# A change to a kernel

A Trainium2 kernel in raw Bass. Each change is traced through the code before it is run; then its result is given, and at the end why.

## The inputs

From the reference program:

~~~python
D_MODEL = 1024
BATCH = 1
SEQ = 1024
DEPTH = 1
HEAD_A = 64
N_HEADS_A = 8
C_A = N_HEADS_A * HEAD_A
R_DECAY = 64
R_ICLR = 64
R_VRES = 32
GN_EPS = HEAD_A * 1e-5
C_B = 512
CONV_W = 3
C_C = 512
POOL_WINDOWS = (2, 4, 8, 16)
N_POOL_GROUPS = 4
G_C = C_C // N_POOL_GROUPS
N_BRANCH = 3
BRANCH_W = 512
NORM_EPS = 1e-6
N_RWKV_IN = 4 * C_A + R_DECAY + R_ICLR
N_CONV_IN = 4 * C_B
N_POOL_IN = 2 * C_C
N_GATE_IN = N_BRANCH * D_MODEL
N_IN = N_RWKV_IN + N_CONV_IN + N_POOL_IN + N_GATE_IN
HEAD_DIM = 64
ATTN_HEADS = 8
ATTN_KV_HEADS = 2
ATTN_GROUP = ATTN_HEADS // ATTN_KV_HEADS
RET_HEADS = 8
ATTN_WIDTH = ATTN_HEADS * HEAD_DIM
KV_WIDTH = ATTN_KV_HEADS * HEAD_DIM
RET_WIDTH = RET_HEADS * HEAD_DIM
MIX_WIDTH = ATTN_WIDTH + RET_WIDTH
IN_PROJ = ATTN_WIDTH + 2 * KV_WIDTH + 4 * RET_WIDTH
WINDOW = 128
BLOCK = 128
RET_CHUNK = 128
ROPE_THETA = 10000.0
D_FF = -(-8 * D_MODEL // (3 * 256)) * 256
EPS = 1e-6
NEG_INF = -1e30
_drawn_inputs = setup_inputs
def setup_inputs(seed=0):
    out = dict(first_inputs(seed))
    for name, value in second_inputs(seed + 1).items():
        if name != "x":
            out[name + "_2"] = value
    return out
def setup_inputs(seed=0):
    import zlib
    import numpy as np
    out = dict(_drawn_inputs(seed))
    spreads = {}
    factors = {'rwkv_w_up': 8.0,
     'rwkv_a0': 3.438,
     'rwkv_gn_b': 6.503,
     'attn_norm_w_2': 4.329,
     'q_norm_w_2': 8.0,
     'k_norm_w_2': 8.0,
     'attn_sink_2': 8.0,
     'ret_norm_w_2': 8.0,
     'ffn_norm_w_2': 5.326}
    for name, (base, spread) in spreads.items():
        noise = np.random.default_rng([zlib.crc32(name.encode()), seed]).standard_normal(out[name].shape)
        drawn = base * np.exp(spread * noise) if base else spread * noise
        out[name] = __import__('jax').numpy.asarray(drawn.astype(out[name].dtype))
    for name, factor in factors.items():
        out[name] = (out[name] * factor).astype(out[name].dtype)
    return out
~~~

## The kernel

This version passes the check below. Parts that the changes do not touch are left out, as marked.

~~~python
from contextlib import ExitStack
import numpy as np
import concourse.bass as bass
from concourse import mybir
F32 = mybir.dt.float32
F32R = mybir.dt.float32r
ALU = mybir.AluOpType
ACT = mybir.ActivationFunctionType
AX_X = mybir.AxisListType.X
P = 128
D = 1024
S = 1024
HS = 512
KT = D // P
HOP = 130.0
SLACK = 0.0
EPS = 1e-6
GN_EPS = 64 * 1e-5
T_R, T_K, T_V, T_Z, T_WA = 0, 4, 8, 12, 16
T_CB, T_CC, T_CU, T_CZ = 17, 21, 25, 29
T_PU, T_PZ, T_G = 33, 37, 41
NT_IN = 65
NT_IN2 = 22
NF = 22
V_PRE, V_POST, V_ATT, V_FFN, V_MU = 0, 8, 16, 24, 32
V_KK, V_KA, V_RK, V_A0, V_GW, V_GB = 49, 53, 57, 61, 65, 69
V_CONV, V_PS, V_RET, V_QN, V_KN = 73, 85, 89, 93, 94
V_IN = 95
V_KA2, V_KA1, V_A0H, V_PSH = 95, 99, 103, 107
V_RETH = 111
V_ALL = 116
C_ID, C_TRI, C_MASK, C_BO, C_HS, C_ONE, C_INV, C_PW = 0, 128, 258, 386, 514, 516, 518, 582
C_ALL = 590
def constants():
    c = np.zeros((P, C_ALL), np.float32)
    c[:, C_ID:C_ID + P] = np.eye(P)
    s = np.arange(P)
    tri = np.zeros((P, 2, 65), np.float32)
    for q in range(2):
        for e in range(65):
            tri[(s // 64 == q) & (s % 64 < e), q, e] = -0.5 * np.exp(-0.5)
    c[:, C_TRI:C_TRI + 130] = tri.reshape(P, 130)
    t = np.arange(64)
    m = np.zeros((2, 64, 2, 64), np.float32)
    m[:, :, 0, :] = (t[:, None] < t[None, :])[None]
    m[:, :, 1, :] = (t[:, None] <= t[None, :])[None]
    c[:, C_MASK:C_MASK + P] = m.reshape(P, P)
    c[:, C_BO:C_BO + P] = (s[:, None] // 64 == s[None, :] // 64)
    c[:, C_HS:C_HS + 2] = (s[:, None] // 64 == np.arange(2)[None, :])
    c[:, C_ONE:C_ONE + 2] = 1.0
    for i in range(4):
        c[:, C_INV + 16 * i:C_INV + 16 * (i + 1)] = 1.0 / np.minimum(np.arange(16) + 1, 2 << i)
    c[:, C_PW:C_PW + 8] = -0.5
    return c
def cols(ap):
    return int(np.prod(ap.shape[1:]))
def in_psum(*aps):
    return any("PSUM" in str(x.space).upper() for x in aps if hasattr(x, "space"))
def tensor_tensor(out, in0, in1, op):
    return lambda e: e.tensor_tensor(out, in0, in1, op), (68 + 1.04 * cols(out), 148 + (165 if op == ALU.pow else 2.12) * cols(out))
def tensor_scalar(out, in0, s1, s2, op0, op1=None):
    if op1 is None:
        return lambda e: e.tensor_scalar(out, in0, s1, s2, op0), (68 + 1.04 * cols(out), 60 + 1.05 * cols(out))
    return lambda e: e.tensor_scalar(out, in0, s1, s2, op0, op1), (68 + 1.04 * cols(out), 60 + 1.05 * cols(out))
def scalar_tensor_tensor(out, in0, scalar, in1, op0, op1):
    return (lambda e: e.scalar_tensor_tensor(out=out, in0=in0, scalar=scalar, in1=in1, op0=op0, op1=op1),
            (128 + 1.04 * cols(out), 0))
def tensor_tensor_reduce(out, *args):
    return lambda e: e.tensor_tensor_reduce(out, *args), (78 + 1.04 * cols(out), 0)
def tensor_reduce(out, in_, axis, op):
    return lambda e: e.tensor_reduce(out, in_, axis, op), (68 + 1.04 * cols(in_), 0)
def tensor_copy(out, in_):
    return lambda e: e.tensor_copy(out, in_), (68 + 0.52 * cols(out), 60 + 3.4 * cols(out))
def reciprocal(out, in_):
    return lambda e: e.reciprocal(out, in_), (68 + 6.3 * cols(out), 0)
def memset(out, value):
    return lambda e: e.memset(out, value), (68 + 0.52 * cols(out), 60 + cols(out))
def activation(out, in_, func, **kw):
    return lambda e: e.activation(out, in_, func, **kw), (120 + 0.84 * cols(out), 0)
def matmul(out, lhsT, rhs, **kw):
    if lhsT.dtype == F32R:
        t = max(0.417 * cols(rhs), 59 if cols(lhsT) <= 64 else 107)
    else:
        t = max(1.667 * cols(rhs), 107 if cols(lhsT) <= 64 else 214)
    return lambda e: e.matmul(out, lhsT, rhs, **kw), (t + 3, 0)
def transpose(out, in_, ident=None):
    if ident is None:
        return lambda e: e.transpose(out, in_), (68 + 1.04 * cols(out), 0)
    return lambda e: e.transpose(out, in_, ident), (109, 0)
def dma_start(out, in_):
    return lambda e: e.dma_start(out, in_), (500, 0)
class Lane:
    def __init__(self, sem, used, times, head, which=0):
        self.sem = sem
        self.used = used
        self.times = times
        self.head = head or self
        self.which = which
        self.count = 0
        self.code = []
        self.passed = {}
        self.clock = 0.0
    def due(self, tokens):
        t = 0.0
        for x in tokens:
            if x is None:
                continue
            if isinstance(x, list):
                t = max(t, self.due(x))
            else:
                t = max(t, self.times[id(x[0]), x[1]])
        return t
    def wait(self, *tokens):
        for t in tokens:
            if t is None:
                continue
            if isinstance(t, list):
                self.wait(*t)
                continue
            sem, value = t
            if self.passed.get(id(sem), 0) < value:
                self.passed[id(sem)] = value
                self.code.append((None, sem, value))
    def spend(self, op, tokens):
        self.clock = max(self.clock, self.due(tokens) + HOP) + op[1][self.which]
    def do(self, op, *tokens):
        self.wait(*tokens)
        self.spend(op, tokens)
        self.count += 1
        self.code.append((op[0], self.sem, 1))
        self.times[id(self.sem), self.count] = self.clock
        return (self.sem, self.count)
    def quiet(self, op, *tokens):
        self.wait(*tokens)
        self.spend(op, tokens)
        self.code.append((op[0], None, 0))
    def dma(self, slot, out, in_, *tokens):
        self.wait(*tokens)
        op = dma_start(out, in_)
        self.spend(op, tokens)
        self.used[id(slot)] = slot
        slot.n += 16
        self.code.append((op[0], slot.sem, 16))
        self.times[id(slot.sem), slot.n] = self.clock + 2000 + int(np.prod(out.shape)) * 4 / 200
        return (slot.sem, slot.n)
    def early(self, tokens):
        return self.due(tokens) + HOP > max(self.clock, self.head.clock) + SLACK
    def at(self, op, *tokens):
        while self.early(tokens):
            yield
        return self.do(op, *tokens)
    def dma_at(self, slot, out, in_, *tokens):
        while self.early(tokens):
            yield
        return self.dma(slot, out, in_, *tokens)
    def play(self, e):
        for fn, sem, value in self.code:
            if fn is None:
                e.wait_ge(sem, value)
            elif sem is None:
                fn(e)
            else:
                fn(e).then_inc(sem, value)
class Slot:
    def __init__(self, t, sem=None):
        self.t = t
        self.sem = sem
        self.n = 0
        self.home = None
        self.after = []
    def done(self, *tokens):
        self.after = list(tokens)
        if self.home is not None:
            self.home.free.append(self)
class Ring:
    def __init__(self, slots):
        self.free = []
        self.add(slots)
    def add(self, slots):
        for s in slots:
            s.home = self
            self.free.append(s)
    def take(self):
        while not self.free:
            yield
        return self.free.pop(0)
def pause(n):
    for _ in range(n):
        yield
def build(nc, io, scratch="Internal"):
    ctx = ExitStack()
    def sem(name):
        return ctx.enter_context(nc.semaphore(name))
    used = {}
    times = {}
    pe = Lane(sem("pe"), used, times, None)
    act = Lane(sem("act"), used, times, pe)
    dve = Lane(sem("dve"), used, times, pe)
    pool = Lane(sem("pool"), used, times, pe, 1)
    sp = Lane(sem("sp"), used, times, pe)
    for x in (pe, act, dve, pool):
        times[id(x.sem), 0] = 0.0
    mem = {"at": 16512}
    def sb(name, shape, dt=F32):
        n = int(np.prod(shape[1:])) * 4
        t = nc.alloc_sbuf_tensor_at(name, list(shape), dt, offset=mem["at"])
        mem["at"] += (n + 31) // 32 * 32
        assert mem["at"] <= 229344, (name, mem["at"])
        return t
    def ring(name, n, shape, dt=F32, dma=False):
        return Ring([Slot(sb(f"{name}{i}", shape, dt), sem(f"{name}{i}s") if dma else None) for i in range(n)])
    def dram(name, shape):
        return nc.dram_tensor(name, shape, F32, kind=scratch).ap()
    banks = [ctx.enter_context(nc.psum_tensor(f"bank{i}", [P, 512], F32)) for i in range(8)]
    ps_main = Ring([Slot(b) for b in banks[0:2]])
    ps_side = Ring([Slot(b) for b in banks[2:5]])
    ps_z = [Slot(b) for b in banks[5:8]]
    def now():
        return [(x.sem, x.count) for x in (pe, act, dve, pool)]
    mixd = dram("mixd", [16, P, S])
    yd = dram("yd", [12, P, S])
    gd = dram("gd", [24, P, S])
    x1d = dram("x1d", [KT, P, S])
    md = dram("md", [KT, P, S])
    d1 = dram("d1", [8, 2, 16, 32, 32])
    d2 = dram("d2", [8, 2, 16, 32, 32])
    vec = sb("vec", [P, V_ALL])
    cst = sb("cst", [P, C_ALL])
    const_at = mem["at"]
    wup = sb("wup", [65, HS])
    aup = sb("aup", [P, HS])
    poolw = sb("poolw", [P, 4, P])
    xn = [[sb(f"xn{h}{x}", [P, KT, HS], F32R) for x in "hl"] for h in range(2)]
    phase_base = mem["at"]
    ident = cst[:, C_ID:C_ID + P]
    raw = ring("raw", 2, [P, 1024], dma=True)
    whl = Ring([Slot((sb(f"wh{i}", [P, 1024], F32R), sb(f"wl{i}", [P, 1024], F32R))) for i in range(2)])
    cslot = Slot(None, sem("cs"))
    units = {}
    def loader(plan, landed):
        for key, src in plan:
            r = yield from raw.take()
            landed[key] = (r, (yield from sp.dma_at(r, r.t[:, :], src, r.after)))
            yield
    def splitter(plan, landed):
        for key, src in plan:
            while key not in landed:
                yield
            w = yield from whl.take()
            r, tok = landed.pop(key)
            hi, lo = w.t
            a = yield from act.at(activation(hi[:, :], r.t[:, :], ACT.Copy), tok, w.after)
            b = (yield from pool.at(tensor_tensor(
                lo[:, :], r.t[:, :], hi[:, :].bitcast(F32), ALU.subtract), tok, a, w.after))
            r.done(a, b)
            units[key] = (w, [a, b])
            yield
    def weight(key):
        while key not in units:
            yield
        return units.pop(key)
    def gemm(bank, waits, terms):
        n = len(terms)
        out = bank
        for i, (ah, al, bh, bl, w) in enumerate(terms):
            pe.quiet(matmul(out, ah, bh, start=(i == 0), stop=False), waits if i == 0 else None, w)
            pe.quiet(matmul(out, ah, bl, start=False, stop=False))
            if i < n - 1:
                pe.quiet(matmul(out, al, bh, start=False, stop=False))
            else:
                tok = pe.do(matmul(out, al, bh, start=False, stop=True))
            yield
        return tok
    t_c = [sp.dma(cslot, vec[:, 0:V_IN], io["vec"])]
    t_x = []
    xs = sb("xs", [P, KT, S])
    xsl = [Slot(None, sem(f"xs{h}")) for h in range(2)]
    for h in range(2):
        for q in range(2):
            t = sp.dma(xsl[h], xs[:, 4 * q:4 * q + 4, HS * h:HS * h + HS],
                       io["x"][4 * q:4 * q + 4, :, HS * h:HS * h + HS].rearrange("k p s -> p k s"))
        t_x.append(t)
        if h == 0:
            t_c = sp.dma(cslot, cst[:, :], io["cst"])
            t_c = sp.dma(cslot, wup[:, :], io["wup"])
            t_c = sp.dma(cslot, aup[64:128, :], io["aup"])
            t_c = sp.dma(cslot, poolw[:, :, :], io["pool_w"].rearrange("g c d -> c g d"))
    sq = sb("sq", [P, KT, HS])
    acc = sb("acc", [P, HS])
    msq = sb("msq", [P, 4])
    rst = sb("rst", [P, 4])
    def rstd(acct, tk, msqt, rstt):
        b = yield from ps_side.take()
        for j in range(4):
            t = (yield from pe.at(matmul(b.t[:, j:j + 1], acct[:, P * j:P * j + P], cst[:, C_ONE:C_ONE + 1],
                             start=True, stop=True), tk, b.after, t_c))
        yield
        t = yield from dve.at(tensor_scalar(msqt[:, :], b.t[:, 0:4], 1.0 / D, EPS, ALU.mult, ALU.add), t)
        b.done(t)
        t = yield from pool.at(tensor_tensor(rstt[:, :], msqt[:, :], cst[:, C_PW:C_PW + 4], ALU.pow), t)
        yield
        b = yield from ps_side.take()
        for j in range(4):
            t = (yield from pe.at(matmul(b.t[:, P * j:P * j + P], rstt[:, j:j + 1].to_broadcast([P, P]), ident,
                             start=True, stop=True), t, b.after))
        yield
        return b, t
    def norm(h, src, t_src, w0, dst, buf, t_free):
        sqt, acct, msqt, rstt, nrm = buf
        tk = None
        for k in range(KT):
            a = yield from act.at(activation(sqt[:, k, :], src(k), ACT.Square), t_src(k), t_free)
            if k == 1:
                tk = yield from dve.at(tensor_tensor(acct[:, :], sqt[:, 0, :], sqt[:, 1, :], ALU.add), a, t_free)
            elif k > 1:
                tk = yield from dve.at(tensor_tensor(acct[:, :], acct[:, :], sqt[:, k, :], ALU.add), a, tk)
            yield
# ... lines 318 to 337 left out
    def drive(main):
        while True:
            queued = len(pe.code)
            try:
                next(main)
            except StopIteration:
                return
            for s in list(streams):
                try:
                    next(s)
                except StopIteration:
                    streams.remove(s)
            if len(pe.code) == queued:
                pe.clock += 100.0
    xtok = [None, None]
    def start():
        for h in range(2):
            xtok[h] = yield from norm(
                h, lambda k, h=h: xs[:, k, HS * h:HS * h + HS], lambda k, h=h: t_x[h], V_PRE, xn[h],
                (sq, acc, msq, rst, sq), [None] if h == 0 else [(pe.sem, pe.count), (act.sem, act.count), (pool.sem, pool.count)])
# ... lines 358 to 373 left out
        s.after = [pool.do(memset(s.t[:, 0:16], 0.0), t_start)] + t_start
# ... lines 375 to 378 left out
    def in_group(n, h, w, wt):
        b = yield from ps_main.take()
        hi, lo = w.t
        tok = yield from gemm(b.t[:, :], b.after, [
            (hi[:, P * k:P * k + P], lo[:, P * k:P * k + P], xn[h][0][:, k, :], xn[h][1][:, k, :],
             [wt, xtok[h][k]]) for k in range(KT)])
        return b, tok
    def store(slot, dst, src, *tokens):
        t = sp.dma(slot, dst, src, *tokens)
        slot.done(t)
        return t
# ... lines 390 to 450 left out
    def silu_tiles(n, w, wt, sz):
        for h in range(2):
            b, t = yield from in_group(n, h, w, wt)
            v = sz.t[:, 16 + HS * h:16 + HS * h + HS]
            ta = act.do(activation(v, b.t[:, :], ACT.Tanh, scale=0.5), t, sz.after)
            td = dve.do(scalar_tensor_tensor(out=v, in0=v, scalar=1.0, in1=b.t[:, :],
                                                                   op0=ALU.add, op1=ALU.mult), ta)
            b.done(td)
        w.done(t)
        return td
    def pool_tiles(i):
# ... lines 462 to 471 left out
        for m in range(i + 1):
# ... lines 473 to 477 left out
            yield
        o = s2 if a is s1 else s1
        iv = cst[:, C_INV + 16 * i:C_INV + 16 * i + 16]
        t1 = dve.do(tensor_tensor(o.t[:, 16:32], a.t[:, 16:32], iv, ALU.mult), tl, t_c, o.after)
# ... lines 482 to 502 left out
    def gate_tile(n, w, wt):
        g = yield from st.take()
        for h in range(2):
            b, t = yield from in_group(T_G + n, h, w, wt)
            ta = act.do(activation(g.t[:, 16 + HS * h:16 + HS * h + HS], b.t[:, :], ACT.Tanh, scale=0.5),
                        t, g.after)
            b.done(ta)
        w.done(t)
        tok_g[n] = store(g, gd[n], g.t[:, 16:16 + S], ta)
# ... lines 512 to 524 left out
    NSEG = 8
# ... lines 526 to 559 left out
    shared = {"chain": [None], "gn": [None], "prep": [None]}
    flags = {}
    def rwkv():
        t0 = [dve.do(memset(tw[64:65, :], 1.0), t_start),
# ... lines 564 to 571 left out
        for s in range(NSEG):
            yield from rwkv_prep(s)
            yield from rwkv_chain(s)
            if "gn" in flags:
                while not flags["gn"]:
                    yield
            flags["gn"] = False
            streams.append(rwkv_out(s))
        while not flags["gn"]:
            yield
        flags["rwkv"] = True
    def rwkv_prep(s):
        t0 = P * s
# ... lines 585 to 588 left out
        def seg(n, a, z):
            return mixd[n:n + 4, :, a:z].rearrange("i p s -> p i s")
# ... lines 591 to 636 left out
        t_e = tb
        ts = yield from dve.at(tensor_scalar(sc[0:64, :], b3.t[0:64, 0:16], 1e-24, None, ALU.max), ts, fr, shared["prep"])
        b3.done(ts)
        ts = yield from dve.at(reciprocal(sc[0:64, :], sc[0:64, :]), ts)
# ... lines 641 to 816 left out
    def rwkv_out(s):
# ... lines 818 to 857 left out
        ya.after = [td]
        tok_y[0] = td
        shared["gn"] = [t, t1, (pool.sem, pool.count)]
        flags["gn"] = True
    drive(phase1())
    mem["at"] = phase_base + 2 * 4096 + 2 * 8192
    done_rwkv = []
    def wait_rwkv():
        while "rwkv" not in flags:
            yield
    drive(wait_rwkv())
    t_p1 = now() + [tok_y[0]] + [x.after for x in st.free]
    ps_side.add(ps_z)
    for z in ps_z:
        z.after = z.after + t_p1[:4]
    def fresh(slot, tokens):
        slot.after = list(tokens)
        return slot
    yh = [sb(f"y{x}", [P, 12, HS], F32R) for x in "hl"]
# ... lines 877 to 884 left out
    outs = [sb("out0", [P, KT, HS])]
    xrs = [Slot(sb("xr0", [P, KT, HS]), sem("xr0s"))]
    assert mem["at"] == phase_base
    mem["at"] = phase_base + 2 * 4096 + 2 * 8192
    outs.append(sb("out1", [P, KT, HS]))
    xrs.append(Slot(sb("xr1", [P, KT, HS]), sem("xr1s")))
    mem["at"] = keep
    wb = {h: [(("br", h, u), io["w_br"][u]) for u in range(12)] for h in range(2)}
    wo = {h: [(("out", h, n), io["w_out"][n]) for n in range(8)] for h in range(2)}
    plan3 = wb[0] + wo[0] + wb[1] + wo[1]
    streams.append(loader(plan3, landed))
    streams.append(splitter(plan3, landed))
    tok_yh = {}
    tok_m = {}
    tok_out = {}
    tok_x1 = {}
    def y_load(h, free):
        for q in (4, 7, 10, 1):
            s = yield from gring.take()
            ids = [10, 11, 0] if q == 10 else [q, q + 1, q + 2]
            for j, i in enumerate(ids):
                t = yield from sp.dma_at(s, s.t[:, j, :], yd[i, :, HS * h:HS * h + HS], tok_y[i] if i > 3 else tok_y[0], s.after)
            yield
            for j, i in enumerate(ids):
                ta = yield from act.at(activation(yh[0][:, i, :], s.t[:, j, :], ACT.Copy), t, free)
                tb = yield from pool.at(tensor_tensor(yh[1][:, i, :], s.t[:, j, :], yh[0][:, i, :].bitcast(F32), ALU.subtract), ta, free)
                tok_yh[h, i] = [ta, tb]
                yield
            s.done(ta, tb)
    gates = {}
    def gate_load(h):
        gv = gd.rearrange("(b n) p s -> n p b s", b=3)
        for n in range(KT):
            s = yield from gring.take()
            gates[h, n] = (s, (yield from sp.dma_at(s, s.t[:, :, :], gv[n, :, :, HS * h:HS * h + HS], s.after,
                                     [tok_g[8 * b + n] for b in range(3)])))
            yield
    def half_streams(h, free):
        yield from y_load(h, free)
        yield from gate_load(h)
    def proj(h):
        held = {}
        idx = 0
        for n in range(KT):
            m = t = None
            for br in (1, 2, 0):
                terms = []
                for k in range(4):
                    u, o = divmod(idx, 8)
                    if u not in held:
                        held[u] = yield from weight(("br", h, u))
                    (wh, wl), wt = held[u][0].t, held[u][1]
                    yk = 4 * br + k
                    while (h, yk) not in tok_yh:
                        yield
                    terms.append((wh[:, P * o:P * o + P], wl[:, P * o:P * o + P], yh[0][:, yk, :], yh[1][:, yk, :],
                                  [wt, tok_yh[h, yk]]))
                    idx += 1
                b = yield from ps_main.take()
                tok = yield from gemm(b.t[:, :], b.after, terms)
                if idx % 8 == 0:
                    held.pop(idx // 8 - 1)[0].done(tok)
                while (h, n) not in gates:
                    yield
                g, tg = gates[h, n]
                p = yield from pring.take()
                td = dve.do(scalar_tensor_tensor(out=p.t[:, :], in0=g.t[:, br, :], scalar=1.0, in1=b.t[:, :],
                                                 op0=ALU.add, op1=ALU.mult), tok, tg, p.after)
                b.done(td)
                if m is None:
                    m, t = p, td
                else:
                    t = dve.do(tensor_tensor(m.t[:, :], m.t[:, :], p.t[:, :], ALU.add), td, t)
                    p.done(t)
            g.done(td)
            ta = act.do(activation(mh[0][:, n, :], m.t[:, :], ACT.Copy), t, shared.get("mfree"), t_p1)
            tb = dve.do(tensor_tensor(mh[1][:, n, :], m.t[:, :], mh[0][:, n, :].bitcast(F32), ALU.subtract), ta,
                        shared.get("mfree"), t_p1)
            m.done(ta, tb)
            tok_m[h, n] = [ta, tb]
        return tok
    def out_proj(h):
        for n in range(KT):
            w, wt = yield from weight(("out", h, n))
            hi, lo = w.t
            b = yield from ps_main.take()
            tok = yield from gemm(b.t[:, :], b.after, [
                (hi[:, P * k:P * k + P], lo[:, P * k:P * k + P], mh[0][:, k, :], mh[1][:, k, :], [wt, tok_m[h, k]])
                for k in range(KT)])
            w.done(tok)
            ta = act.do(activation(outs[h][:, n, :], b.t[:, :], ACT.Copy, scale=0.5), tok, shared["outfree"])
            b.done(ta)
            tok_out[h, n] = ta
        shared["mfree"] = tok
    def sum_squares(src, wait_src, tk_free):
        tk = prev = None
        for k in range(KT):
            w = yield from wait_src(k)
            p = yield from pring.take()
            ta = yield from act.at(activation(p.t[:, :], src(k), ACT.Square), w, p.after)
            if k == 0:
                prev = (p, ta)
            elif k == 1:
                tk = yield from dve.at(tensor_tensor(acc3[:, :], prev[0].t[:, :], p.t[:, :], ALU.add), ta, prev[1], tk_free)
                prev[0].done(tk)
                p.done(tk)
            else:
                tk = yield from dve.at(tensor_tensor(acc3[:, :], acc3[:, :], p.t[:, :], ALU.add), ta, tk)
                p.done(tk)
            yield
        return tk
    def post(h):
        out, xr = outs[h], xrs[h]
        tx = yield from sp.dma_at(xr, xr.t[:, :, :], io["x"][:, :, HS * h:HS * h + HS].rearrange("k p s -> p k s"), shared["outfree"])
        def w_out(k):
            while (h, k) not in tok_out:
                yield
            return tok_out[h, k]
        tk = yield from sum_squares(lambda k: out[:, k, :], w_out, shared.get("accfree"))
        b, t1 = yield from rstd(acc3, tk, ms3, rs3)
        tp = {}
        for k in range(KT):
            p = yield from pring.take()
            t = (yield from dve.at(scalar_tensor_tensor(out=p.t[:, :], in0=out[:, k, :], scalar=vec[:, V_POST + k:V_POST + k + 1],
                                            in1=b.t[:, :], op0=ALU.mult, op1=ALU.mult), t1, p.after, tok_out[h, k]))
            lane = pool if k % 2 else dve
            tp[k] = yield from lane.at(tensor_tensor(xr.t[:, k, :], p.t[:, :], xr.t[:, k, :], ALU.add), t, tx)
            p.done(tp[k])
            if k % 2:
                yield
        b.done(t)
        def w_x(k):
            return tp[k]
            yield
        tk = yield from sum_squares(lambda k: xr.t[:, k, :], w_x, (pe.sem, pe.count))
        for q in range(2):
            tok_x1[h, q] = (yield from sp.dma_at(xr, x1d[4 * q:4 * q + 4, :, HS * h:HS * h + HS].rearrange("k p s -> p k s"),
                                  xr.t[:, 4 * q:4 * q + 4, :], [tp[4 * q + j] for j in range(4)]))
        b, t1 = yield from rstd(acc3, tk, ms3, rs3)
        toks = []
        for k in range(KT):
            p = yield from pring.take()
            t = (yield from dve.at(scalar_tensor_tensor(out=p.t[:, :], in0=xr.t[:, k, :], scalar=vec[:, V_ATT + k:V_ATT + k + 1],
                                            in1=b.t[:, :], op0=ALU.mult, op1=ALU.mult), t1, p.after))
            th = yield from act.at(activation(xn[h][0][:, k, :], p.t[:, :], ACT.Copy), t, shared["outfree"])
            tl = (yield from pool.at(tensor_tensor(xn[h][1][:, k, :], p.t[:, :], xn[h][0][:, k, :].bitcast(F32), ALU.subtract),
                         th, shared["outfree"]))
            p.done(tl, th)
            toks.append([th, tl])
            if k % 2:
                yield
        b.done(t)
        shared["accfree"] = (pe.sem, pe.count)
        xtok[h] = toks
        shared["outend"] = now() + [tok_x1[h, 0], tok_x1[h, 1]]
        flags["post", h] = True
    def phase3():
        for h in range(2):
            shared["outfree"] = t_p1 if h == 0 else [shared["yfree"], now()]
            tok = yield from proj(h)
            shared["yfree"] = tok
            if h == 0:
                streams.append(half_streams(1, [tok]))
            else:
                shared["outfree"] = [tok]
                while ("post", 0) not in flags:
                    yield
                shared["outfree"] = [tok, shared["outend"]]
            streams.append(post(h))
            yield from out_proj(h)
        while ("post", 1) not in flags:
            yield
    streams.append(half_streams(0, t_p1))
    drive(phase3())
    R0 = phase_base + 2 * 4096 + 2 * 8192
    t_p3 = [tok_out[1, KT - 1]] + [x.after for x in gring.free] + [(pe.sem, pe.count)]
    mem["at"] = R0
    pt_r = Ring([fresh(Slot([sb(f"pt{x}{i}", [P, HS], F32R) for x in "hl"]), t_p3) for i in range(2)])
    sm = sb("sm", [P, 4, 384])
    kz = sb("kz", [P, 8, 2, 128])
    stt = sb("stt", [P, 2, 8, 64])
    sg = Ring([fresh(Slot(sb(f"sg{i}", [P, S]), sem(f"sg{i}s")), t_p3) for i in range(5)])
    rt_r = Ring([fresh(Slot(sb(f"rt{i}", [P, S]), sem(f"rt{i}s")), t_p3) for i in range(1)])
    cos = sb("cos", [P, S])
    sin = sb("sin", [P, S])
    dmt = sb("dmt", [P, 8, P])
    xi = sb("xi", [P, 4, 2, P])
    amask = sb("amask", [P, 384])
    dec = sb("dec", [P, 32])
    zet = sb("zet", [P, 16])
    gch = sb("gch", [P, 8])
    rq_s = sb("rq_s", [P, 8, 8])
    rk_s = sb("rk_s", [P, 16])
    sml = sb("sml", [P, 80])
    ret_s = sb("ret_s", [P, 32])
    os_r = Ring([fresh(Slot(sb(f"os{i}", [64, HS]), sem(f"os{i}s")), t_p3) for i in range(1)])
    h_at = mem["at"]
    vhl = [sb(f"v{x}", [P, 8, P], F32R) for x in "hl"]
    kd = Slot(sb("kd", [P, 2, S]), sem("kds"))
    qat = [sb(f"qa{i}", [P, S]) for i in range(4)]
    vtm = sb("vtm", [P, 8, P])
    ro = sb("ro", [P, 4, P])
    keep = mem["at"]
    mem["at"] = const_at
    rsq = sb("rsq", [P, HS])
    inn = [sb(f"inn{i}", [P, 4, 128]) for i in range(2)]
    mem["at"] = keep
    c2 = Slot(None, sem("c2s"))
    for dst, src in ((cos, io["cos"]), (sin, io["sin"]), (amask, io["amask"]), (dec, io["dec"])):
        t_c2 = sp.dma(c2, dst[:, :], src, t_p3)
    idx = Slot(dmt, sem("idxs"))
    t_idx = sp.dma(idx, kz[:, 0:2, :, :].rearrange("p a b c -> p (a b c)")[:, 0:512], io["idx"], t_p3)
    order2 = [4, 5, 0, 1, 2, 3]
    for i in range(4):
        order2 += [14 + i, 10 + i, 6 + i, 18 + i]
    AHEAD = 4
    plan4 = [(("in2", n, 0), io["w_in2"][n]) for n in order2[:AHEAD]]
    plan4 += [(("in2", n, 1), io["w_in2"][n]) for n in order2[:AHEAD]]
    plan4 += [(("in2", n, 2), io["w_in2"][n]) for n in order2[AHEAD:]]
    for h in range(2):
        plan4 += [(("o2", h, n), io["w_out2"][n]) for n in range(8)]
        if h == 0:
            plan4 += [(("o2", h, 8), io["w_out2"].rearrange("n p c -> p n c")[:, :, 7 * P:8 * P])]
    for g0 in range(0, NF, 4):
        fs = range(g0, min(g0 + 4, NF))
        for f in fs:
            plan4 += [(("g", f), io["w_gate"][f]), (("u", f), io["w_up"][f])]
        plan4 += [(("d", f), io["w_down"][f]) for f in fs]
    streams.append(loader(plan4, landed))
    streams.append(splitter(plan4, landed))
    tok_md = {}
    rdy = {}
    def tables():
        t = (yield from dve.at(tensor_scalar(
            sml[:, 0:24], dec[:, 0:24], -1.0, None, ALU.mult), t_c2))
        t = yield from dve.at(tensor_tensor(dec[:, 0:24], dec[:, 0:24], sml[:, 0:24], ALU.min), t)
        n1 = kz[:, 0, 0, :]
        n2 = kz[:, 0, 1, :]
        ar_ = [kz[:, 1, 0, :], kz[:, 1, 1, :]]
        for h in range(8):
            a = yield from dve.at(tensor_scalar(dmt[:, h, :], n1, dec[:, h:h + 1], None, ALU.mult), t, t_idx)
            a = (yield from dve.at(scalar_tensor_tensor(out=dmt[:, h, :], in0=n2, scalar=dec[:, 8 + h:9 + h], in1=dmt[:, h, :],
                                            op0=ALU.mult, op1=ALU.add), a))
            a = yield from act.at(activation(dmt[:, h, :], dmt[:, h, :], ACT.Exp), a)
            if h % 2:
                yield
        rdy["dmt"] = a
        for i in range(4):
            for d in range(2):
                a = yield from act.at(activation(xi[:, i, d, :], ar_[d], ACT.Exp, scale=dec[:, 16 + 2 * i + d:17 + 2 * i + d]), t, t_idx)
        for d in range(2):
            a = yield from act.at(activation(zet[:, 8 * d:8 * d + 8], dec[:, 8 * d:8 * d + 8], ACT.Exp, scale=dec[:, 24 + d:25 + d]), t)
        a = yield from act.at(activation(gch[0:64, :], dec[0:64, 0:8], ACT.Exp, scale=128.0), t)
        a = yield from act.at(activation(gch[64:128, :], dec[64:128, 8:16], ACT.Exp, scale=128.0), t)
        rdy["tab"] = a
        yield
    def in2_group(n, h, w, wt):
        b = yield from ps_main.take()
        hi, lo = w.t
        tok = yield from gemm(b.t[:, :], b.after, [
            (hi[:, P * k:P * k + P], lo[:, P * k:P * k + P], xn[h][0][:, k, :], xn[h][1][:, k, :],
             [wt, xtok[h][k]]) for k in range(KT)])
        return b, tok
    def plain(x, scale=1.0):
        def evac(h, b, t):
            a = act.do(activation(x.t[:, HS * h:HS * h + HS], b.t[:, :], ACT.Copy, scale=scale), t, x.after)
            b.done(a)
            return a
        return evac
    def gated(x):
        def evac(h, b, t):
            v = x.t[:, HS * h:HS * h + HS]
            a = act.do(activation(v, b.t[:, :], ACT.Tanh, scale=0.5), t, x.after)
            a = dve.do(scalar_tensor_tensor(out=v, in0=v, scalar=1.0, in1=b.t[:, :], op0=ALU.add, op1=ALU.mult), a)
            b.done(a)
            return a
        return evac
    def rope(x, t_x, dst, t_dst):
        xs_ = yield from rt_r.take()
        for q in range(4):
            p0, p1 = 32 * q, 32 * (q ^ 1)
            t = yield from sp.dma_at(xs_, xs_.t[p0:p0 + 32, :], x.t[p1:p1 + 32, :], t_x, xs_.after)
        a = yield from dve.at(tensor_tensor(x.t[:, :], x.t[:, :], cos[:, :], ALU.mult), t_x, t, t_c2)
        yield from pause(3)
        b = yield from pool.at(tensor_tensor(xs_.t[:, :], xs_.t[:, :], sin[:, :], ALU.mult), t, t_c2)
        yield from pause(4)
        c = yield from dve.at(tensor_tensor(dst, x.t[:, :], xs_.t[:, :], ALU.add), a, b, t_dst)
        xs_.done(c)
        return c
    def head_norm(n, x, t_x, w):
        sq_ = yield from rt_r.take()
        ta = yield from act.at(activation(sq_.t[:, :], x.t[:, :], ACT.Square), t_x, sq_.after)
        tw_ = yield from act.at(activation(x.t[:, :], x.t[:, :], ACT.Copy, scale=w), t_x)
        yield from pause(2)
        b = yield from ps_side.take()
        for j in range(8):
            t = (yield from pe.at(matmul(b.t[:, 2 * j:2 * j + 2], sq_.t[:, P * j:P * j + P], cst[:, C_HS:C_HS + 2],
                             start=True, stop=True), ta, b.after))
        sq_.done(t)
        yield
        o = sml[:, 16 * n:16 * n + 16]
        t = yield from dve.at(tensor_scalar(o, b.t[:, 0:16], 1.0 / 64, EPS, ALU.mult, ALU.add), t)
        b.done(t)
        return o, t, tw_
    def k_side(x, t_x):
        o, t, tw_ = yield from head_norm(0, x, t_x, vec[:, V_KN:V_KN + 1])
        pw = cst[:, C_PW:C_PW + 1].to_broadcast([P, 16])
        t = yield from pool.at(tensor_tensor(rk_s[:, :], o, pw, ALU.pow), t)
        tr = yield from rope(x, tw_, x.t[:, :], None)
        bb = []
        for j in range(2):
            b = yield from ps_side.take()
            for q in range(4):
                for kv in range(2):
                    c = 2 * (4 * j + q) + kv
                    tb = (yield from pe.at(matmul(b.t[64 * kv:64 * kv + 64, P * q:P * q + P], rk_s[:, c:c + 1].to_broadcast([P, 64]), ident,
                                      start=True, stop=True), t, b.after))
            yield
            r = []
            for kv in range(2):
                rows = slice(64 * kv, 64 * kv + 64)
                r.append((yield from dve.at(tensor_tensor(kd.t[rows, kv, HS * j:HS * j + HS], x.t[rows, HS * j:HS * j + HS],
                                              b.t[rows, :], ALU.mult), tb, tr, t_p3)))
            b.done(r)
            bb += r
        x.done(bb)
        t = yield from sp.dma_at(kd, kd.t[64:128, 0, :], kd.t[0:64, 0, :], bb)
        t = yield from sp.dma_at(kd, kd.t[0:64, 1, :], kd.t[64:128, 1, :], bb)
        rdy["k"] = [t, bb]
    def v_side(x, t_x):
        for j in range(2):
            b = yield from ps_side.take()
            for q in range(4):
                t = yield from pe.at(transpose(b.t[:, P * q:P * q + P], x.t[:, P * (4 * j + q):P * (4 * j + q) + P], ident), t_x, b.after)
            yield
            hi, lo = vhl[0][:, 4 * j:4 * j + 4, :].rearrange("p a b -> p (a b)"), vhl[1][:, 4 * j:4 * j + 4, :].rearrange("p a b -> p (a b)")
            ta = yield from act.at(activation(hi, b.t[:, :], ACT.Copy), t, t_p3)
            td = yield from dve.at(tensor_tensor(lo, b.t[:, :], hi.bitcast(F32), ALU.subtract), ta, t_p3)
            b.done(td)
        x.done(t)
        rdy["v"] = [ta, td]
    def q_side(i, x, t_x):
        o, t, tw_ = yield from head_norm(1 + i, x, t_x, vec[:, V_QN:V_QN + 1])
        pw = cst[:, C_PW:C_PW + 1].to_broadcast([P, 16])
        t = yield from pool.at(tensor_tensor(o, o, pw, ALU.pow), t)
        t = yield from pool.at(tensor_scalar(rq_s[:, :, 2 * i:2 * i + 2], o.rearrange("p (b h) -> p b h", b=8), 0.125, None, ALU.mult), t)
        while ("post", 1) not in flags:
            yield
        tr = yield from rope(x, tw_, qat[i][:, :], [shared["outend"]])
        x.done(tr)
        rdy["q", i] = [tr, t]
    def attention():
        for kv in range(2):
            for key in ("k", "v", ("q", 2 * kv), ("q", 2 * kv + 1)):
                while key not in rdy:
                    yield
            need = [rdy["k"], rdy["v"], rdy["q", 2 * kv], rdy["q", 2 * kv + 1]]
            for b in range(8):
                j0, j1 = max(0, b - 1), min(8, b + 2)
                nk = j1 - j0
                W = P * nk
# ... lines 1246 to 1250 left out
                for hh in range(4):
# ... lines 1252 to 1257 left out
                    t = (yield from dve.at(tensor_tensor_reduce(sm[:, hh, 0:W], bank.t[:, 0:W], mk, rq_s[:, b, h:h + 1], -3.0e38,
                                                    ALU.add, ALU.max, mx[:, hh:hh + 1]), t, t_c2, fs))
                    bank.done(t)
                    tt_.append(t)
                sk = sinks[:, 4 * kv:4 * kv + 4]
                t = yield from dve.at(tensor_tensor(mx, mx, sk, ALU.max), tt_, t_c2)
                t1 = yield from dve.at(tensor_scalar(nm, mx, -1.0, None, ALU.mult), t)
                t2 = yield from dve.at(tensor_tensor(es, sk, mx, ALU.subtract), t)
# ... lines 1266 to 1305 left out
        shared["attend"] = now() + [t]
        flags["att"] = True
    def roped(x, t_x, key):
        rdy[key] = yield from rope(x, t_x, x.t[:, :], None)
    def retention(i, xv, tv0, xk, xq):
        while "tab" not in rdy:
            yield
        prev = shared.get("ret", [])
# ... lines 1314 to 1321 left out
        xv.done(t)
        while ("rk", i) not in rdy:
            yield
        tks = rdy["rk", i]
# ... lines 1326 to 1368 left out
        for hh in range(2):
            bkv[hh][0].done(t_s)
        while ("rq", i) not in rdy:
            yield
        tqs = rdy["rq", i]
# ... lines 1374 to 1380 left out
        for j in range(2):
# ... lines 1382 to 1430 left out
            shared["rot"] = t1
            while ("rg", i, j) not in rdy:
                yield
            yield
# ... lines 1435 to 1443 left out
        shared["ret"] = [(pe.sem, pe.count), (dve.sem, dve.count), (act.sem, act.count)]
        flags["ret", i] = True
    sinks = sb("sinks", [P, 8])
    t_c2 = sp.dma(c2, sinks[:, :], io["sink"], t_p3)
    def phase4():
        streams.append(tables())
        first = {}
        for h in range(2):
            if h == 1:
                while ("post", 1) not in flags:
                    yield
            for n in order2[:AHEAD]:
# ... lines 1456 to 1503 left out
    def mix_load(h):
        for k in range(KT):
            key = ("a", h) if k < 4 else (k, h)
            if k == 4:
                while "att" not in flags:
                    yield
            while key not in tok_md or (k < 4 and "att" not in flags):
                yield
            x = yield from sg.take()
# ... lines 1513 to 1520 left out
    def h_group(h, n, terms):
        b = yield from ps_main.take()
        tok = yield from gemm(b.t[:, :], b.after, terms)
        d = hh_[h].t[:, n, :]
        td = dve.do(tensor_tensor(d, d, b.t[:, :], ALU.add), tok, t_ld[h], tok_h.get((h, n)))
        b.done(td)
        tok_h[h, n] = td
        return tok
    def mterm(w, wt, h, k, o):
        while (h, k) not in tok_mx:
            yield
        return (w.t[0][:, P * o:P * o + P], w.t[1][:, P * o:P * o + P], xn[h][0][:, k, :], xn[h][1][:, k, :],
                [wt, tok_mx[h, k]])
    def ffn_norm(h, t_free):
        tk = prev = None
        for k in range(KT):
            while ("hdone", h, k) not in flags:
                yield
            p = yield from tring.take()
# ... lines 1540 to 1553 left out
        toks = []
        while ("o2done", h) not in flags:
            yield
        t_free = flags["o2done", h]
        for k in range(KT):
            p = yield from tring.take()
# ... lines 1560 to 1569 left out
        b.done(t)
        flags["ffn", h] = True
    def phase5():
        streams.append(mix_load(0))
        while "att" not in flags:
            yield
        for h in range(2):
# ... lines 1577 to 1585 left out
        streams.append(mix_load(1))
        while ("ret", 3) not in flags:
            yield
        free = now()
# ... lines 1590 to 1593 left out
        for n in range(KT):
            t = yield from h_group(0, n, [(yield from mterm(w, wt, 0, KT - 1, n))])
            flags["hdone", 0, n] = True
        w.done(t)
        flags["o2done", 0] = t
        streams.append(ffn_norm(1, None))
        for n in range(KT):
# ... lines 1601 to 1605 left out
            w.done(t)
            flags["hdone", 1, n] = True
        flags["o2done", 1] = t
        free = now() + [x.after for x in sg.free]
        whl.add([fresh(x, free) for x in w_slots])
        aring.add([fresh(x, free) for x in a_slots])
    aring = Ring([])
    def ffn_group(w, wt, h):
        b = yield from ps_main.take()
        hi, lo = w.t
        while ("ffn", h) not in flags:
            yield
        tok = yield from gemm(b.t[:, :], b.after, [
            (hi[:, P * k:P * k + P], lo[:, P * k:P * k + P], xn[h][0][:, k, :], xn[h][1][:, k, :], [wt, xtok[h][k]])
            for k in range(KT)])
        return b, tok
# ... lines 1622 to 1635 left out
    def phase6():
        for g0 in range(0, NF, 4):
# ... lines 1638 to 1643 left out
            for f, h in sched:
                if f not in held:
                    a = yield from aring.take()
                    held[f] = [a, {}] + [(yield from weight(("g", f))), (yield from weight(("u", f)))]
# ... lines 1648 to 1678 left out
        def _(e):
            sp.play(e)
        @block.tensor
        def _(e):
            pe.play(e)
        @block.scalar
        def _(e):
            act.play(e)
        @block.vector
        def _(e):
            dve.play(e)
        @block.gpsimd
        def _(e):
            pool.play(e)
    ctx.close()
def layout(inputs):
    f = lambda n: np.asarray(inputs[n], np.float32)
    cols = lambda v: v.reshape(-1, P).T
    def pack(w):
        k, n = w.shape
        return np.ascontiguousarray(w.reshape(k // P, P, n // P, P).transpose(2, 1, 0, 3).reshape(n // P, P, k))
    def branch(w):
        t = w[[1, 2, 0]].reshape(3, 4, P, KT, P).transpose(3, 0, 1, 2, 4).reshape(12, 8, P, P)
        return np.ascontiguousarray(t.transpose(0, 2, 1, 3).reshape(12, P, 1024))
    vec = np.concatenate([
# ... lines 1704 to 1707 left out
        np.tile(f("q_norm_w_2")[0], 2)[:, None], np.tile(f("k_norm_w_2")[0], 2)[:, None]], axis=1)
    inv = 10000.0 ** (-np.arange(0, 64, 2, dtype=np.float32) / np.float32(64))
    ang = (np.arange(S, dtype=np.float32)[None, :] * inv.astype(np.float32)[:, None]).astype(np.float32)
    cos = np.tile(np.cos(ang), (4, 1)).astype(np.float32)
    sin = np.tile(np.concatenate([-np.sin(ang), np.sin(ang)]), (2, 1)).astype(np.float32)
# ... lines 1713 to 1753 left out
def kernel(**inputs):
    import concourse.bacc as bacc
    from concourse.bass_utils import run_bass_kernel_spmd
    nc = bacc.Bacc("TRN2", target_bir_lowering=False, num_devices=1)
    arrays = {"in_" + k: v for k, v in layout(inputs).items()}
    io = {k[3:]: nc.dram_tensor(k, v.shape, F32, kind="ExternalInput").ap() for k, v in arrays.items()}
    io["out"] = nc.dram_tensor("out", [KT, P, S], F32, kind="ExternalOutput").ap()
    build(nc, io)
    r = run_bass_kernel_spmd(nc, [arrays], core_ids=[0])
    return np.ascontiguousarray(r.results[0]["out"].reshape(D, S).T)[None]
~~~

## The check

Each version is built for the chip and then run in the instruction-level simulator with its race detector on. The run must end, and the outputs must be finite and agree with the reference within bounds. A version can fail by a data race, a semaphore race, a deadlock, NaN or inf, wrong values, a read of memory that it has not written, or a refusal by the build. The simulator fills memory that was never written with NaN and refuses most reads of bytes that still belong to an earlier tile.

## Change 1, to the kernel above

~~~diff
--- before.py
+++ after.py
@@ -13,7 +13,7 @@
 HS = 512
 KT = D // P
 HOP = 130.0
-SLACK = 0.0
+SLACK = 600.0
 EPS = 1e-6
 GN_EPS = 64 * 1e-5
 T_R, T_K, T_V, T_Z, T_WA = 0, 4, 8, 12, 16
@@ -144,7 +144,7 @@
         self.times[id(slot.sem), slot.n] = self.clock + 2000 + int(np.prod(out.shape)) * 4 / 200
         return (slot.sem, slot.n)
     def early(self, tokens):
-        return self.due(tokens) + HOP > max(self.clock, self.head.clock) + SLACK
+        return self.due(tokens) + HOP > max(self.clock, self.head.clock) + (0.0 if self.head is self else SLACK)
     def at(self, op, *tokens):
         while self.early(tokens):
             yield
@@ -1052,8 +1052,6 @@
                 shared["outfree"] = [tok, shared["outend"]]
             streams.append(post(h))
             yield from out_proj(h)
-        while ("post", 1) not in flags:
-            yield
     streams.append(half_streams(0, t_p1))
     drive(phase3())
     R0 = phase_base + 2 * 4096 + 2 * 8192
~~~

### Trace

1. Hunks in diff order.
   - `SLACK` goes from 0.0 to 600.0. No buffer or semaphore is touched.
   - `early` adds 0.0 for the lane whose head is itself (`pe`) and 600 for `act`, `dve`, `pool`, `sp`. This alters when `at` and `dma_at` emit.
   - `phase3` loses its closing `while ("post", 1) not in flags: yield`. This touches the hand-over from `outs[1]`, `xrs[1]` and the `pring` slots to the buffers that begin at `R0`.

2. `SLACK` and `early`. Could earlier emission skip a wait or form a cycle? `at` ends in `self.do(op, *tokens)`, and `do` begins with `self.wait(*tokens)`, whatever `early` returned. A token is `(self.sem, self.count)` or `(slot.sem, slot.n)` of an instruction already in a lane, so every `at` waits only on things emitted before it. For `pe`, `Lane(..., None)` gives `self.head = self`, hence 0.0 as before. The emission order moves, but explicit token waits remain. The line `self.wait(*tokens)` closes this hunk on its own.

3. The removed wait: the state when `phase3` ends.
   - For h = 1 the code runs `streams.append(post(h))`, then `yield from out_proj(h)`.
   - In `out_proj(1)` at n = 0, the copy to `outs[1][:, 0, :]` sets `tok_out[1, 0]`. At n = 4 the same happens for k = 4, and `post(1)` can follow behind it.
   - At n = 7, `gemm` yields after its eighth term and then returns. The copy is emitted, `tok_out[1, 7] = ta` is set, the loop ends, `shared["mfree"] = tok` runs and the generator finishes. There is no yield between the last copy and the end.
   - `drive` catches `StopIteration` and returns before its `for s in list(streams)` loop, so no stream advances after `tok_out[1, 7]` exists.
   - `w_out(7)` in `post(1)` spins on `(h, k) not in tok_out`. The Square of `out[:, 7, :]` is therefore certainly not emitted, nor are the later `V_POST` multiplies that read all eight k.

4. Does the phase 4 code respect those pending reads? The bytes are added from `R0 = phase_base + 24576`.
   - `out1` was placed with `mem["at"] = phase_base + 2 * 4096 + 2 * 8192`, the same address. Its size is 8·512·4 = 16384, so it covers R0+0 to 16384 and k = 7 covers 14336 to 16384. `xr1` covers 16384 to 32768.
   - Phase 4: `pt_r` has 2 slots of 2 tiles at 2048, 0 to 8192. `sm` is 4·384·4 = 6144, to 14336. `kz` is 8192, to 22528. `stt` is 4096, to 26624. `sg0` runs to 30720 and `sg1` to 34816.
   - The index load writes `kz[:, 0:2, :, :]`, 512 floats = 2048 bytes, at 14336 to 16384. That is exactly `out1` k = 7.

5. What orders that DMA? `t_idx = sp.dma(idx, ..., io["idx"], t_p3)` is a direct call, emitted at once. `t_p3` holds `tok_out[1, KT - 1]`, the `after` lists of free `gring` slots and `(pe.sem, pe.count)`. These cover the producer of k = 7, and none can cover the unemitted Square or DVE read. Earlier waits on `sp` cannot name their counts either.

6. Might the readers wait for the DMA instead? The Square in `sum_squares` waits on `w = tok_out[1, 7]` and `p.after`. The later `scalar_tensor_tensor` waits on `t1, p.after, tok_out[h, k]`. None names `idxs`. The token `t_idx` is taken only in `tables()`, which is appended after `post(1)`. If a `tables` instruction entered DVE first, the DVE read would be ordered behind the overwrite and take index data. For the Square, the DMA write and the ACT read start from the same producer with nothing between them. The Trainium architecture page says engines are independent and unsynchronised concurrent access to the same memory is a hazard.

7. Do the later guards help? `phase4` waits for `("post", 1)` only before its h = 1 groups. `q_side` waits on `outend` only before its rope into `qat`. Neither stands before the index load. The first `sg` slots have `after = t_p3`, and `sg0` and part of `sg1` lie over `xr1`, which `post(1)` still has to add into, read and store to `x1d`. Copies through `plain` for h = 0 can write there before those uses. Much of `phase4` is left out, so this second overlap stays supporting evidence.

8. Weighing. The slack hunk keeps all token waits. The removed loop leaves an index DMA writing `out1` k = 7 while ACT still has to square it and DVE to scale it, an overlap fixed by addresses and by how `drive` exits. Wrong norm values may follow, but the unordered DMA write against ACT's read should be met first by the race detector. The forecast is a data race.

Verdict before the run: it fails with a data race (chance of passing: 3 in 100).

### Result

The version failed with a data race.

~~~text
RaceCondition: Single-core race (core 0)
WRITE(kz_134) without proper synchronization with prior op READ(out1_127) which is Activation instruction #559, but this WRITE is only synchronized with Activation instructions through #558. The current op is SDMA packets on HWDGE queue of SP (qSPDynamicHW) engines 0,1,2,3,4,5,6,7,8,9,10,11,12,13,14,15 (#347 on engine 0).
Prior Instruction I-14949 : ACT Activation wait:S[act]>=558 out=[dt.float32@pr1_117_set:[[512, 128], [1, 512]]] in=[dt.float32@out1_127_set+3584:[[4096, 128], [1, 512]], 0, 1, 0] func=ActivationFunctionType.Square  update:S[act]++1
Current Instruction I-911 :  SP DMACopy out=[dt.float32@kz_134_set:[[2048, 128], [1, 512]]] in=[dt.float32@in_idx_set:[[512, 128], [1, 512]]] queue=qSPDynamicHW mode=Copy oob_is_err=True cce_op=AluOpType.bypass single_packet=False ant_dge_precooked=True  update:S[idxs]+=16
~~~

## Why change 1 failed

Another version passed the same check. Against the failing version:

~~~diff
--- before.py
+++ after.py
@@ -13,7 +13,7 @@
 HS = 512
 KT = D // P
 HOP = 130.0
-SLACK = 600.0
+SLACK = 0.0
 EPS = 1e-6
 GN_EPS = 64 * 1e-5
 T_R, T_K, T_V, T_Z, T_WA = 0, 4, 8, 12, 16
@@ -1052,6 +1052,8 @@
                 shared["outfree"] = [tok, shared["outend"]]
             streams.append(post(h))
             yield from out_proj(h)
+        while ("post", 1) not in flags:
+            yield
     streams.append(half_streams(0, t_p1))
     drive(phase3())
     R0 = phase_base + 2 * 4096 + 2 * 8192
~~~

The rule comes from the code: a DMA into reused SBUF must be ordered after the last compute readers, here by a wait on them or on an instruction ordered after them, and `t_p3` can only name instructions already emitted. `drive` returns on `StopIteration` before it advances the streams. Without the closing loop, `phase3` ends in the same step in which `out_proj(1)` sets `tok_out[1, 7]`, so `post(1)` has not emitted its Square of `out[:, 7, :]`.

Then `sp.dma(idx, ...)` goes out with `t_p3`, which knows the Activation producer #558 but not its reader #559. The bytes agree: `out1+3584` floats is 14336 bytes, and `kz` starts at 8192 + 6144 = 14336 above `R0`. Both accesses cover 2048 bytes per partition.

The restored `while ("post", 1) not in flags: yield` is a cure. `drive` now runs until `post(1)` is fully emitted, and `(pe.sem, pe.count)` in `t_p3` then names an `rstd` matmul. The first `rstd` waits on the sum of Squares; the second waits, through `tp`, on the `V_POST` reads. Returning `SLACK` to 0.0 is not what removes this race: without the loop, `drive` would still return before `post(1)` could emit that Square, whatever value `SLACK` has.

A chip can be harmed: the Trainium architecture page makes unsynchronised concurrent access a real hazard, and the index load can replace `out1` data before the Square or the `V_POST` multiply reads it. Not run on a chip.

The trace in hindsight. The forecast was right. Step 3 decided it, with the `drive` exit before the stream loop, and steps 4 and 5 supplied the exact overlap and the missing token. The recounted offsets hold: `out1` k = 7 and the index load both span 14336 to 16384. One sentence of step 2 claims too much: `self.wait(*tokens)` does not close the slack hunk on its own, because snapshots such as `now()` and `(pe.sem, pe.count)` name only what has been emitted when they are taken, and the hunk moves emission. That gap played no part in this race. 

The result settles the pair: DMA write against the ACT Square, #559 against #558. It does not settle step 7's second overlap of `sg0` and `sg1` with `xr1`, which rested partly on left-out `phase4` lines. In the passing version `post(1)` is wholly emitted before those slots are built, and its run reported no race. The DVE read named in step 6 is likely exposed too, but the message does not name it.

To carry over. When a change removes a host-side loop that waits for a generator to finish emitting, check whether tokens collected right afterwards, such as `t_p3`, still cover every pending reader of the memory reused next.
